# A change to a kernel

A Trainium2 kernel in raw Bass. Each change is traced through the code before it is run; then its result is given, and at the end why.

## The inputs

From the reference program:

~~~python
D_MODEL = 1024
BATCH = 1
SEQ = 1024
DEPTH = 2
DEC_BATCH = 8
DEC_SEQ = 4
PAST_LEN = 4096
PAGE_SIZE = 128
N_A_LAYERS = DEPTH // 2
N_B_LAYERS = DEPTH - N_A_LAYERS
D_CONV = D_MODEL
CONV_A_WIDTH = 31
HEAD_DIM = 64
N_HEADS = D_MODEL // HEAD_DIM
D_FF = ((8 * D_MODEL // 3 + 127) // 128) * 128
FFN_CONV_WIDTH = 3
Q_BLOCK = 128
SB_BIAS_INIT = -6.0
EPS = 1e-6
kernel_name = "yoco_conformer_stickbreaking_step"
_drawn_inputs = setup_inputs
def setup_inputs(seed: int = 0) -> dict:
    key = jax.random.key(seed)
    ks = iter(jax.random.split(key, 40))
    f32 = jnp.float32
    n_pages = PAST_LEN // PAGE_SIZE
    n_used = DEC_BATCH * n_pages
    n_pool = n_used + max(n_used // 4, 1)
    hd = N_HEADS * HEAD_DIM
    def nrm(shape, scale):
        return jax.random.normal(next(ks), shape, f32) * scale
    def gain(shape):
        return 1.0 + nrm(shape, 0.02)
    x_prompt = nrm((BATCH, SEQ, D_MODEL), 1.0)
    x_sample = nrm((DEC_BATCH, DEC_SEQ, D_MODEL), 1.0)
    state_conv_a = nrm((N_A_LAYERS, DEC_BATCH, CONV_A_WIDTH - 1, D_CONV), 0.5)
    state_ffn_conv = nrm((DEPTH, DEC_BATCH, FFN_CONV_WIDTH - 1, D_FF), 1.0)
    cache_k = nrm((n_pool, PAGE_SIZE, N_HEADS, HEAD_DIM), 1.0)
    cache_v = nrm((n_pool, PAGE_SIZE, N_HEADS, HEAD_DIM), 1.0)
    perm = jax.random.permutation(next(ks), n_pool)
    page_table = perm[:n_used].reshape(DEC_BATCH, n_pages).astype(jnp.int32)
    return {
        'x_prompt': x_prompt,
        'x_sample': x_sample,
        'state_conv_a': state_conv_a,
        'state_ffn_conv': state_ffn_conv,
        'cache_k': cache_k,
        'cache_v': cache_v,
        'page_table': page_table,
        'norm_mix_pre': gain((DEPTH, D_MODEL)),
        'norm_mix_post': gain((DEPTH, D_MODEL)),
        'norm_ffn_pre': gain((DEPTH, D_MODEL)),
        'norm_ffn_post': gain((DEPTH, D_MODEL)),
        'conv_w_glu': nrm((N_A_LAYERS, D_MODEL, 2 * D_CONV), D_MODEL ** -0.5),
        'conv_b_glu': nrm((N_A_LAYERS, 2 * D_CONV), 0.02),
        'conv_w_dw': nrm((N_A_LAYERS, CONV_A_WIDTH, D_CONV), CONV_A_WIDTH ** -0.5),
        'conv_b_dw': nrm((N_A_LAYERS, D_CONV), 0.02),
        'conv_ln_g': gain((N_A_LAYERS, D_CONV)),
        'conv_ln_b': nrm((N_A_LAYERS, D_CONV), 0.02),
        'conv_w_out': nrm((N_A_LAYERS, D_CONV, D_MODEL), D_CONV ** -0.5),
        'conv_b_out': nrm((N_A_LAYERS, D_MODEL), 0.02),
        'kv_norm': gain((D_MODEL,)),
        'w_k': nrm((D_MODEL, hd), D_MODEL ** -0.5),
        'w_v': nrm((D_MODEL, hd), D_MODEL ** -0.5),
        'w_q': nrm((N_B_LAYERS, D_MODEL, hd), D_MODEL ** -0.5),
        'w_o': nrm((N_B_LAYERS, hd, D_MODEL), hd ** -0.5),
        'sb_bias': SB_BIAS_INIT + nrm((N_B_LAYERS, N_HEADS), 0.1),
        'ffn_w_gate': nrm((DEPTH, D_MODEL, D_FF), D_MODEL ** -0.5),
        'ffn_w_up': nrm((DEPTH, D_MODEL, D_FF), D_MODEL ** -0.5),
        'ffn_w_dw': nrm((DEPTH, FFN_CONV_WIDTH, D_FF), FFN_CONV_WIDTH ** -0.5),
        'ffn_w_down': nrm((DEPTH, D_FF, D_MODEL), D_FF ** -0.5),
    }
def setup_inputs(seed=0):
    import zlib
    import numpy as np
    out = dict(_drawn_inputs(seed))
    spreads = {}
    factors = {'norm_ffn_post': 3.723, 'kv_norm': 2.83}
    for name, (base, spread) in spreads.items():
        noise = np.random.default_rng([zlib.crc32(name.encode()), seed]).standard_normal(out[name].shape)
        drawn = base * np.exp(spread * noise) if base else spread * noise
        out[name] = __import__('jax').numpy.asarray(drawn.astype(out[name].dtype))
    for name, factor in factors.items():
        out[name] = (out[name] * factor).astype(out[name].dtype)
    return out
~~~

## The kernel

This version passes the check below. Parts that the changes do not touch are left out, as marked.

~~~python
from contextlib import ExitStack
import concourse.bass as bass
from concourse import mybir
F32 = mybir.dt.float32
F32R = mybir.dt.float32r
I32 = mybir.dt.int32
ALU = mybir.AluOpType
ACT = mybir.ActivationFunctionType
ds = bass.ds
P = 128
D = 1024
KB = D // P
NP = 1024
DB, DQ = 8, 4
NS = DB * DQ
T = NP + NS
TT = NP // P
# ... lines 18 to 20 left out
ST = CW - 1
# ... lines 22 to 26 left out
NH = T // 2
HP1 = NP - NH
CH = [(0, 352), (352, 352), (704, 352)]
CW2 = NH // 2
(V_MIX_PRE, V_MIX_POST, V_FFN_PRE, V_FFN_POST, V_BGLU, V_BDW, V_LNG, V_LNB, V_BOUT, V_KV, V_DW) = (
    0, 2, 4, 6, 8, 10, 11, 12, 13, 14, 15)
NV = V_DW + CW
RING = 2
PE_TAPS = (10, 10, 10, 10, 10, 10, 10, 16)
EV = 16
# ... lines 37 to 39 left out
def yoco_step(nc, ins, outs):
# ... lines 41 to 47 left out
    ROW = 4 * T
    H_AT, AR_AT = base, base + KB * ROW
    WT_AT = AR_AT + 30 * ROW
    TB_AT = WT_AT + 6 * 4096
    SM_AT = TB_AT + 4 * ROW
    small = [SM_AT]
    def at(name, shape, dt, offset):
        return nc.alloc_sbuf_tensor_at(name, shape, dt, offset=offset)
# ... lines 56 to 62 left out
    hT = at("hT", [P, KB, T], F32, H_AT)
    xh = at("xh", [P, KB, T], F32R, AR_AT)
    xl = at("xl", [P, KB, T], F32R, AR_AT + 8 * ROW)
# ... lines 66 to 69 left out
    srow = at("srow", [120, 2, D], F32, AR_AT + 18 * ROW)
    WIN = ST + NP + 2
    UW = WIN + DB * (ST + DQ)
    UP = (UW + 7) // 8 * 8
    u = [at(f"u{j}", [P, UP], F32, O2 + j * 4 * UP) for j in range(2)]
    stA = at("stA", [P, KB, DB * ST], F32, O2 + 8 * UP)
# ... lines 76 to 80 left out
    def bench(name, n, shape=(P, NH)):
        return at(name, list(shape), F32, TB_AT + n * SL)
    xl32 = at("xl32", [P, KB, T], F32, AR_AT + 8 * ROW)
    frow0 = at("frow0", [19, FF], F32, AR_AT + 20 * ROW)
    junk = [at(f"junk{j}", [P, D], F32, TB_AT + 4096 * j) for j in range(2)]
# ... lines 86 to 104 left out
    tok = [at(f"tok{j}", [P, 5, P], F32, TB_AT + 2 * SL + j * 2560) for j in range(2)]
    aT = at("aT", [P, KB, T], F32, H_AT)
# ... lines 107 to 142 left out
    spot[0] = max(spot[0], AR_AT + 16 * ROW)
    kr = [stack(f"kr{j}", [P, D]) for j in range(KR)]
    vr = [stack(f"vr{j}", [P, D]) for j in range(VR - 2)] + late[1]
    kp, qp, vp = ([stack(f"{n}0", sh), late[0][i]] for i, (n, sh) in enumerate((("kp", [P, NP]), ("qp", [P, NP]), ("vp", [P, TT, P]))))
    assert spot[0] <= AR_AT + 30 * ROW, spot[0] - AR_AT - 30 * ROW
    rest = [at(f"rest{hh}", [P, 512], F32, TB_AT + 12416 + hh * 2048) for hh in range(2)]
    beta = [at(f"beta{hh}", [P, 512], F32, TB_AT + 4224 + hh * 2048) for hh in range(2)]
    wq = [at(f"wq{hh}", [P, 512], F32, TB_AT + 8320 + hh * 2048) for hh in range(2)]
    wt = [at(f"wt{hh}", [P, 512], F32, TB_AT + hh * 2048) for hh in range(2)]
# ... lines 152 to 154 left out
    later = at("later", [P, 512], F32, WT_AT + 6144)
    sq = [at(f"sq{k}", [P, T], F32, AR_AT + (8 + k) * ROW) for k in range(KB)]
    raw = [at(f"raw{j}", [P, KB, P], F32, WT_AT + j * 4096) for j in range(RING)]
    whi = [at(f"whi{j}", [P, KB, P], F32R, WT_AT + 8192 + j * 4096) for j in range(RING)]
    wlo = [at(f"wlo{j}", [P, KB, P], F32R, WT_AT + 16384 + j * 4096) for j in range(RING)]
    tmp = [at(f"tmp{j}", [P, T], F32, TB_AT + j * ROW) for j in range(2)]
    acc = at("acc", [P, T], F32, TB_AT + 2 * ROW)
    sig = at("sig", [P, T], F32, TB_AT)
    val = at("val", [P, T], F32, TB_AT + ROW)
    diag0 = at("diag0", [P, 10, P], F32, TB_AT + 2 * ROW)
# ... lines 165 to 171 stand in the diff
    CV = TB_AT + 8 * GP
    cv = [at(f"cv{j}", [P, NH], F32, CV + j * 4 * NH) for j in range(2)]
    gel = at("gel", [P, NH], F32, CV + 8 * NH)
    assert CV + 12 * NH <= TB_AT + 6 * SL
    ident = tiny("ident", [P, P])
    mean1 = tiny("mean1", [P, P])
    rs_x = at("rs_x", [P, NH], F32, small[0])
    om = tiny("om", [P, 256])
    oc = tiny("oc", [P, DB, HD])
    wz = at("wz", [P, KB, EV], F32, small[0] - 3072)
    ring_e = [acc1, rs_x]
# ... lines 183 to 187 left out
    vec = tiny("vec", [P, KB, NV])
# ... lines 189 to 194 left out
    with ExitStack() as ctx:
        PS = ctx.enter_context(nc.psum_tensor("PS", [P, 8, 512], F32))
        def sem(name):
            return ctx.enter_context(nc.semaphore(name))
# ... lines 199 to 201 left out
        x_sq, x_rt, x_rs, x_dg, x_sp, st_pe, st_a = (sem(f"load_{x}") for x in (
# ... lines 203 to 206 left out
        w_hi, w_lo, w_used = sem("weights_hi_made"), sem("weights_lo_made"), sem("weights_used")
        ps_a = sem("psum_read_act")
        n_sq, n_mean, n_rt, n_rs = (sem(f"norm_{x}") for x in ("squares", "mean", "root", "scale"))
# ... lines 210 to 212 left out
        n_t, n_hi, n_lo = sem("scaled"), sem("scaled_hi"), sem("scaled_lo")
        p_t, p_h = sem("post_scaled"), sem("residual_added")
        tr_pe, tr_v = sem("transposed"), sem("transposes_read_dve")
        g_sig, g_ev, g_u, g_win, g_dg, g_tap, g_cin, g_cv, g_tr, g_tre, g_dve, g_out, g_of, g_ut = (sem(f"glu_{x}") for x in (
            "sigmoid", "value_copied", "u", "window_states", "diagonals", "tap_sums", "tap_sums_copied", "conv", "state_transposed",
            "state_read", "vector_step", "state_stored", "state_buffer_free", "state_gathered"))
        g_z, g_wz, g_fa, g_sd = (sem(f"glu_{x}") for x in ("neighbours_added", "paired_taps", "first_taps", "samples_summed"))
        l_m, l_xc, l_t, l_dg, l_rs, l_z, l_sq = (sem(f"ln_{x}") for x in ("mean", "centred", "scaled", "diagonal", "scale_spread", "sums_cleared", "squares_paired"))
        f_cv, f_gel, f_p, f_hi, f_lo, f_v, f_st, f_ft = (sem(f"ffn_{x}") for x in (
            "conv", "gelu", "product", "product_hi", "product_lo", "vector_step", "rows_transposed", "rows_read"))
# ... lines 223 to 244 left out
        block = ctx.enter_context(nc.Block())
# ... lines 246 to 248 left out
        def ps(s, c, w):
            return PS[:, 3 * s + c, 0:w]
        first, uses, at_t, released, done_by = {}, {}, 0, [], {"act": 0, "dve": 0, "gate": 0}
        ffn_order = [f"{x}{{0}}{h}" for h in (0, 1) for x in ("up", "down")]
        for name in (["glu", "out00", "out01"] + [x.format(0) for x in ffn_order] + ["kv0", "kv1", "q0", "q1", "out10", "out11"]
# ... lines 254 to 257 left out
            for by in {"glu": [], "out": ["act"] * 8, "up": ["gate" if name[-1] == "0" else "act", "dve"] * FB, "down": ["act"] * 8, "kv": ["act"] * 16,
# ... lines 259 to 272 left out
        def load_tile(sp, t, b, src, nb):
            sp.wait_ge(w_lo, t + 1)
# ... lines 275 to 277 left out
        def split_hi(act, t, turn, b):
            act.wait_ge(w_raw[b], 16 * (turn + 1))
            act.wait_ge(w_used, t + 1)
            nc.scalar.copy(whi[b][:], raw[b][:]).then_inc(w_hi, 1)
        def split_lo(dve, t, b):
            dve.wait_ge(w_hi, t + 1)
            nc.vector.tensor_tensor(wlo[b][:], raw[b][:], whi[b][:].bitcast(F32), ALU.subtract).then_inc(w_lo, 1)
        def product(pe, t, b, s, nb, k0, hi, lo, chunks, start, stop, split=None):
            pe.wait_ge(w_lo, t + 3)
            for k in range(nb):
                if split is not None:
                    pe.wait_ge(n_lo, KB * split + k + 1)
                for wt, x in ((whi, hi), (whi, lo), (wlo, hi)):
                    for c, (c0, w) in enumerate(chunks):
                        mm = nc.tensor.matmul(ps(s, c, w), wt[b][:, k, :], x[:, k0 + k, c0:c0 + w],
                                              start=start and k == 0 and wt is whi and x is hi,
                                              stop=stop and k == nb - 1 and wt is wlo)
            mm.then_inc(w_used, 1)
        vec_rows = [(V_MIX_PRE, A["norm_mix_pre"], 2), (V_MIX_POST, A["norm_mix_post"], 2),
# ... lines 297 to 301 left out
        def load_sp(sp):
# ... lines 303 to 308 left out
            sp.wait_ge(x_sp, 2)
# ... lines 310 to 317 left out
        def load_pool(pool):
            for t, v in ((ident, 0.0), (mean1, 1.0 / D), (std, 1.0), (eps, EPS), (eps_k, EPS * 2.0 ** -20), (ssum, 1.0)):
# ... lines 320 to 325 left out
            nc.gpsimd.affine_select(out=ident[:], in_=ident[:], compare_op=ALU.not_equal, fill=1.0, base=0,
# ... lines 327 to 331 left out
        def load_pe(pe):
            def turned(t):
                n = P if t < TT else NS
                pe.wait_ge(ld_x[t], 16)
                if X_AFTER[t] is not None:
                    pe.wait_ge(tr_v, X_AFTER[t] + 1)
                for k in range(KB):
                    mm = nc.tensor.transpose(PS[:, X_BANK[t] + k // 4, (k % 4) * P:(k % 4) * P + n],
                                             xtok[0:n, t, k * P:(k + 1) * P], ident[0:n, 0:n])
                mm.then_inc(tr_pe, 1)
            def scales(part):
                pe.wait_ge(x_dg, part + 1)
                pe.wait_ge(tr_v, (1, EARLY)[part])
                if part == 0:
                    pe.wait_ge(g_wz, 1)
                for c in (2 * part, 2 * part + 1):
                    mm = nc.tensor.matmul(PS[:, 4 + c, 0:CW2], mean1[:], spread[:, CW2 * c:CW2 * c + CW2], start=True, stop=True)
                mm.then_inc(x_sp, 1)
# ... lines 350 to 353 left out
            for k in range(KB):
                mm = nc.tensor.transpose(PS[:, 4, k * NV:(k + 1) * NV], vrow[:, k * P:(k + 1) * P], ident[0:NV, 0:NV])
            mm.then_inc(st_pe, 1)
# ... lines 357 to 361 left out
        def load_act(act):
            for r, src, n in vec_rows:
                act.dma_start(vrow[r:r + n, :], src).then_inc(ld_v, 16)
            act.wait_ge(cst, 2)
            table("sqrt_and_others")
            for t in range(TT + 1):
                n = P if t < TT else NS
                act.wait_ge(ld_x[t], 16)
                if t >= 2:
                    act.wait_ge(x_sq, t - 1)
                nc.scalar.activation(junk[t % 2][0:n, :], xtok[0:n, t, :], ACT.Square, accum_out=ssum[0:n, t:t + 1]).then_inc(x_sq, 1)
                for a, b in ((0, EARLY), (EARLY, TT + 1)):
# ... lines 374 to 385 stand in the diff
                dve.wait_ge(tr_pe, t + 1)
                j = X_BANK[t]
                nc.vector.tensor_copy(hT[:, :, t * P:t * P + n],
                                      PS[:, j:j + 2, :].rearrange("p c (a n) -> p (c a) n", a=4)[:, :, 0:n]).then_inc(tr_v, 1)
            def inverse_roots(part, a, b):
                dve.wait_ge(x_rt, part + 1)
                nc.vector.reciprocal(std[:, a:b], std[:, a:b]).then_inc(x_rs, 1)
                dve.wait_ge(x_rs, part + 1)
                full_ = min(b, TT)
                ins_ = nc.vector.tensor_tensor(spread[:, a * P:full_ * P].rearrange("p (t n) -> p t n", n=P),
                                               bass.AP(ident, 0, [(P, P), (0, full_ - a), (1, P)]),
                                               bass.AP(std, a, [(10, P), (1, full_ - a), (0, P)]), ALU.mult)
                if b > TT:
                    ins_ = nc.vector.tensor_scalar(spread[:, NP:T], ident[:, 0:NS], std[:, TT:TT + 1], None, ALU.mult)
                ins_.then_inc(x_dg, 1)
            dve.wait_ge(cst, 2)
            for t in range(EARLY):
                turned(t)
            dve.wait_ge(st_pe, 1)
            nc.vector.tensor_copy(vec[:, :, :], PS[:, 4, 0:KB * NV].rearrange("p (k v) -> p k v", k=KB)).then_inc(g_wz, 1)
            inverse_roots(0, 0, EARLY)
            turned(EARLY)
            turned(EARLY + 1)
            dve.wait_ge(g_wz, 1)
            nc.vector.tensor_tensor(wz[:, :, 0:EV - 1], vec[:, :, V_DW:V_DW + 2 * EV - 2:2], vec[:, :, V_DW + 1:V_DW + 2 * EV - 2:2], ALU.add)
            nc.vector.tensor_copy(wz[:, :, EV - 1], vec[:, :, V_DW + CW - 1]).then_inc(g_wz, 1)
# ... lines 412 to 428 stand in the diff
            for m in range(1, KB):
                load_tile(sp, 2 * m, 0, cols(w_glu, KB + m), KB)
                load_tile(sp, 2 * m + 1, 1, cols(w_glu, m), KB)
        def glu_pe(pe):
# ... lines 433 to 439 stand in the diff
                if m >= 1:
                    pe.wait_ge(g_cin, m)
                for j in range(PE_TAPS[m]):
                    a = EV - PE_TAPS[m] + j
                    mm = nc.tensor.matmul(PS[:, 6, :], diag(m, j), pair_sums(m)[:, a:a + 512], start=j == 0, stop=j == PE_TAPS[m] - 1)
                mm.then_inc(g_tap, 1)
            def states(m):
                pe.wait_ge(g_ut, m + 1)
                if m >= 1:
                    pe.wait_ge(g_tre, m)
                else:
                    pe.wait_ge(f_ft, 1)
                nc.tensor.transpose(PS[0:ST, 7, 0:P], ut[:, 0:ST], ident[:, :])
                for j in range(2):
                    mm = nc.tensor.transpose(PS[0:120, 7, (j + 1) * P:(j + 2) * P],
                                             ut[:, ST + 120 * j:ST + 120 * j + 120], ident[:, :])
                mm.then_inc(g_tr, 1)
            def state_rows(r):
                pe.wait_ge(ld_s, 48)
                if r == 1:
                    pe.wait_ge(st_a, 1)
                for k in range(4 * r, 4 * r + 4):
                    for j in range(2):
# ... lines 463 to 472 stand in the diff
                if m == 0:
                    pe.wait_ge(st_a, 2)
                    ffn_rows_pe(pe, 0, frow0, 7)
                if m == KB - 1:
                    ln_pe_mean(pe, 0, KB - 2)
                taps(m)
                if m + 1 < KB:
                    gate_or_value(m + 1, 1)
                states(m)
        def table(name):
            nc.scalar.preload_act_table_set(name)
        def windows(m):
            return u[m % 2][:, WIN:UW].rearrange("p (b w) -> p b w", b=DB)
        def diag(m, j):
            if m % 2 == 0:
                return diag0[:, j, :]
            if j >= 14:
                return diag0[:, j - 14, :]
            return diag1[:, j, :] if j < 6 else diag2[:, j - 6, :]
        def second(m, n0, n1):
# ... lines 493 to 510 stand in the diff
                    act.wait_ge(g_u, m)
                for c, (c0, w) in enumerate(CH):
                    ins_ = nc.scalar.activation(sig[:, c0:c0 + w], ps(0, c, w), ACT.Sigmoid, bias=vec[:, m, V_BGLU + 1:V_BGLU + 2])
                ins_.then_inc(g_sig, 1)
            def value(m):
                act.wait_ge(w_used, 2 * m + 4)
                if m >= 1:
                    act.wait_ge(g_u, m)
                for c, (c0, w) in enumerate(CH):
                    ins_ = nc.scalar.activation(val[:, c0:c0 + w], ps(1, c, w), ACT.Identity, bias=vec[:, m, V_BGLU:V_BGLU + 1])
                ins_.then_inc(g_ev, 1)
            def tails(m):
# ... lines 523 to 526 left out
                nc.scalar.copy(ut[:, 0:ST], u[m % 2][:, NP:NP + ST])
                nc.scalar.copy(ut[:, ST:ST + DB * ST].rearrange("p (b s) -> p b s", b=DB),
                               windows(m)[:, :, DQ:DQ + ST]).then_inc(g_ut, 1)
            def first_taps(m):
                us = u[m % 2]
                if m < KB - 1:
                    act.wait_ge(g_sd, m + 1)
                    nc.scalar.activation(mT[:, m, NP:T], mT[:, m, NP:T], ACT.Identity, bias=vec[:, m, V_BDW:V_BDW + 1])
                else:
                    act.wait_ge(g_u, m + 1)
                    act.wait_ge(g_cv, m)
                    act.wait_ge(g_tap, m)
                nc.scalar.activation(second(m, 0, 513), us[:, 0:1025:2], ACT.Copy, scale=vec[:, m, V_DW:V_DW + 1]).then_inc(g_fa, 1)
                nc.scalar.activation(mT[:, m, 0:NP:2], us[:, 1:1024:2], ACT.Copy, scale=vec[:, m, V_DW + 1:V_DW + 2]).then_inc(g_fa, 1)
            def taps_out(m):
                act.wait_ge(g_tap, m + 1)
                if m == KB - 1:
                    act.wait_ge(g_cv, m)
                nc.scalar.activation(mT[:, m, 1:NP:2], PS[:, 6, :], ACT.Identity, bias=vec[:, m, V_BDW:V_BDW + 1]).then_inc(g_cin, 1)
            def states_out(m):
                act.wait_ge(g_tr, m + 1)
                if m >= 1:
# ... lines 549 to 572 stand in the diff
                if m + 1 < KB:
                    gate(m + 1)
                    split_hi(act, 2 * m + 4, m + 2, 0)
                if m == 0:
                    act.wait_ge(f_st, 1)
# ... lines 578 to 586 stand in the diff
                states_out(m)
                if m + 2 < KB:
                    states_in(m + 2)
        def glu_pool(pool):
            for m in range(KB):
                pool.wait_ge(g_tre, m + 1)
                pool.dma_start(oc_p[0, 0][:, m * P:(m + 1) * P], ustg[0:ST, 0, :]).then_inc(g_out, 16)
                for j in range(2):
                    pool.dma_start(oc_s[0].rearrange("b s d -> (b s) d")[120 * j:120 * j + 120, m * P:(m + 1) * P],
                                   ustg[:, j + 1, :]).then_inc(g_out, 16)
                pool.wait_ge(g_out, 48 * (m + 1))
                pool.sem_inc(g_of, 1)
        def glu_dve(dve):
            steps = [0]
            def then(ins_):
                steps[0] += 1
                ins_.then_inc(g_dve, 1)
            def own(n=0):
                dve.wait_ge(g_dve, steps[0] - n)
            def samples(m, prods):
                win = bass.AP(u[m % 2], WIN, [(UP, P), (ST + DQ, DB), (1, DQ), (1, CW)])
                wv = bass.AP(vec, m * NV + V_DW, [(KB * NV, P), (0, DB), (0, DQ), (1, CW)])
                dve.wait_ge(g_win, m + 1)
                dve.wait_ge(g_u, m + 1)
                then(nc.vector.tensor_tensor(prods.rearrange("p (b q w) -> p b q w", b=DB, q=DQ), win, wv, ALU.mult))
                own()
                smp = mT[:, m, NP:T]
# ... lines 614 to 616 left out
                else:
                    then(red)
                    own()
                    nc.vector.tensor_scalar(smp, smp, vec[:, m, V_BDW:V_BDW + 1], None, ALU.add).then_inc(g_sd, 1)
            split_lo(dve, 2, 0)
            for m in range(KB):
# ... lines 623 to 625 left out
                if m >= 2:
                    dve.wait_ge(g_tap, m - 1)
                    dve.wait_ge(g_ut, m - 1)
                nc.vector.tensor_tensor(us[:, ST:ST + NP], val[:, 0:NP], sig[:, 0:NP], ALU.mult)
                nc.vector.tensor_tensor(windows(m)[:, :, ST:ST + DQ], val[:, NP:T].rearrange("p (b q) -> p b q", b=DB),
                                        sig[:, NP:T].rearrange("p (b q) -> p b q", b=DB), ALU.mult).then_inc(g_u, 1)
                if m < KB - 1:
                    split_lo(dve, 2 * m + 3, 1)
# ... lines 634 to 637 left out
                if m == KB - 1:
                    dve.wait_ge(g_tap, m)
# ... lines 640 to 642 left out
                def tap_into(d, src, w):
                    then(nc.vector.scalar_tensor_tensor(out=d, in0=src, scalar=w, in1=d, op0=ALU.mult, op1=ALU.add))
                def weight(tap):
                    return vec[:, m, V_DW + tap:V_DW + tap + 1]
                n = EV - PE_TAPS[m]
                for a in range(EV):
                    paired = a - (EV - 1 - n)
# ... lines 650 to 657 left out
                    if 2 <= a < EV - 1:
                        own(1)
                    if 1 <= a < EV - 1:
                        tap_into(odd, us[:, 2 * a + 1:2 * a + 1024:2], weight(2 * a + 1))
                    if 0 <= paired < n:
# ... lines 663 to 667 left out
                        tap_into(both, pair_sums(m)[:, paired:paired + 512], wz[:, m, paired:paired + 1])
                    if a == 5 and 2 * m + 4 < first["out00"] + 2:
                        split_lo(dve, 2 * m + 4, 0)
# ... lines 671 to 676 left out
                nc.vector.scalar_tensor_tensor(out=odd, in0=odd, scalar=vec[:, m, V_BDW:V_BDW + 1], in1=even[:, 0:512],
                                               op0=ALU.add, op1=ALU.add).then_inc(g_cv, 1)
            samples(KB - 1, sig[:, 0:NS * CW])
        PARTS = ((0, P), (P, P), (2 * P, P), (3 * P, P), (4 * P, NH - 4 * P))
# ... lines 681 to 713 left out
        def ln_act_mean(act):
            act.wait_ge(l_m, 2)
            nc.scalar.copy(two(mean_h1[:]), PS[:, 2:4, 0:CW2]).then_inc(l_mc, 1)
        def ln_act_root(act, half, q):
# ... lines 718 to 720 left out
            nc.scalar.activation(std[0:w, 5 * half + 4:5 * half + 5], PS[0:w, bank, 4:5], ACT.Sqrt, bias=eps_k[0:w, 0:1],
                                 scale=2.0 ** -20).then_inc(n_rt, 1)
        def ln_dve_centre(dve, half, s0):
# ... lines 724 to 734 left out
            for k in range(KB):
                block = two(mT[:, k, cols_])
                mean = PS[:, 0:2, 0:CW2] if half == 0 else two(mean_h1[:])
                nc.vector.tensor_tensor(block, block, mean, ALU.subtract).then_inc(l_xc, 1)
# ... lines 739 to 743 left out
        def ln_dve_spread(dve, half, q):
# ... lines 745 to 752 left out
            nc.vector.tensor_scalar(spread[:, half * NH + 4 * P:half * NH + NH], ident[:, 0:w], std[:, 5 * half + 4:5 * half + 5], None,
                                    ALU.mult).then_inc(l_dg, 1)
        def ln_dve_scale(dve, half, k0, k1):
            dve.wait_ge(l_rs, 1 + half)
            cols_ = slice(half * NH, half * NH + NH)
            def low(k):
                dve.wait_ge(n_hi, KB * (1 + half) + k + 1)
                nc.vector.tensor_tensor(xl[:, k, cols_], xl32[:, k, cols_], xh[:, k, cols_].bitcast(F32),
                                        ALU.subtract).then_inc(n_lo, 1)
            for k in range(k0, k1):
                block = mT[:, k, cols_].rearrange("p (c w) -> p c w", c=2)
                nc.vector.tensor_tensor(block, block, PS[:, 4 + 2 * half:6 + 2 * half, 0:CW2], ALU.mult).then_inc(l_t, 1)
# ... lines 765 to 767 left out
        def ln_act(act, half, k0, k1):
            cols_ = slice(half * NH, half * NH + NH)
            for k in range(k0, k1):
                act.wait_ge(l_t, KB * half + k + 1)
                nc.scalar.activation(xl32[:, k, cols_], mT[:, k, cols_], ACT.Silu, bias=vec[:, k, V_LNB:V_LNB + 1],
                                     scale=vec[:, k, V_LNG:V_LNG + 1]).then_inc(n_t, 1)
                act.wait_ge(n_t, KB * (1 + half) + k + 1)
                nc.scalar.copy(xh[:, k, cols_], xl32[:, k, cols_]).then_inc(n_hi, 1)
        def set_free(pe, use):
            if use >= 3:
                by, done = released[use - 3]
                pe.wait_ge({"act": ps_a, "dve": f_p, "gate": f_g}[by], done)
# ... lines 780 to 785 left out
        def two(ap):
            return ap.rearrange("p (c w) -> p c w", c=2)
        def half_product(pe, t, use, hi, lo, nb=KB, k0=0, start=True, stop=True, made=None, split=CW2, kw=0, used=True):
            if start:
                set_free(pe, use)
            pe.wait_ge(w_lo, t + 3)
            s = 2 * (use % 3)
            for k in range(nb):
                if made is not None:
                    pe.wait_ge(n_lo, KB * made + k + 1)
# ... lines 796 to 800 left out
            if used:
                mm.then_inc(w_used, 1)
# ... lines 803 to 830 left out
        def root(act, kind, n, dst):
            c = CHAIN.index((kind, n))
            act.wait_ge(c_mean, c + 1)
            nc.scalar.activation(two(dst[:]), PS[:, 6:8, 0:CW2], ACT.Sqrt, bias=eps[:, 0:1]).then_inc(c_rt, 1)
# ... lines 835 to 849 left out
        def square_h(act, w, k, half, ring, post=None):
# ... lines 851 to 854 left out
            nc.scalar.activation(ring[k % 2][:], hT[:, k, half * NH:half * NH + NH], ACT.Square).then_inc(h_sq, 1)
# ... lines 856 to 861 left out
        def post(dve, p, k, src, gain, rs_, half):
            nc.vector.scalar_tensor_tensor(out=src, in0=src, scalar=vec[:, k, gain:gain + 1], in1=rs_[:],
                                           op0=ALU.mult, op1=ALU.mult).then_inc(p_t, 1)
# ... lines 865 to 867 left out
        def x_scaled(dve, k, half, gain, rs_, lo32):
            nc.vector.scalar_tensor_tensor(out=lo32[:, k, :], in0=hT[:, k, half * NH:half * NH + NH],
                                           scalar=vec[:, k, gain:gain + 1], in1=rs_[:],
                                           op0=ALU.mult, op1=ALU.mult).then_inc(n_t, 1)
        def x_high(act, a, k, hi, lo32):
            act.wait_ge(n_t, KB * a + k + 1)
            nc.scalar.copy(hi[:, k, :], lo32[:, k, :]).then_inc(n_hi, 1)
        def x_low(dve, a, k, hi, lo, lo32):
            dve.wait_ge(n_hi, KB * a + k + 1)
            nc.vector.tensor_tensor(lo[:, k, :], lo32[:, k, :], hi[:, k, :].bitcast(F32), ALU.subtract).then_inc(n_lo, 1)
        def x_plain_high(act, a, k, half, p, gain, hi):
            act.wait_ge(p_h, KB * p + k + 1)
            nc.scalar.activation(hi[:, k, :], hT[:, k, half * NH:half * NH + NH], ACT.Copy, scale=vec[:, k, gain:gain + 1]).then_inc(n_hi, 1)
        def x_plain_low(dve, a, k, half, gain, hi, lo):
            dve.wait_ge(n_hi, KB * a + k + 1)
            nc.vector.scalar_tensor_tensor(out=lo[:, k, :], in0=hT[:, k, half * NH:half * NH + NH], scalar=vec[:, k, gain:gain + 1],
                                           in1=hi[:, k, :].bitcast(F32), op0=ALU.mult, op1=ALU.subtract).then_inc(n_lo, 1)
# ... lines 885 to 895 left out
        def out_pe(pe, layer, half):
            c0 = half * NH
# ... lines 898 to 911 left out
        def out_evac(act, layer, half, n):
# ... lines 913 to 917 left out
            if layer == 0:
                ins_ = nc.scalar.activation(dst, out2(use), ACT.Identity, bias=bias)
            else:
                ins_ = nc.scalar.copy(dst, out2(use))
            ins_.then_inc(ps_a, 1)
        def out_act0(act, layer):
            if layer == 1:
                for k in range(KB):
                    nc.scalar.copy(xh[:, k, 0:NH], aT[:, k, 0:NH]).then_inc(n_hi, 1)
            for n in range(KB):
                if layer == 1 and n <= 1:
                    for k in range(4 * n, 4 * n + 4):
                        nc.scalar.copy(xh[:, k, NH:T], aT[:, k, NH:T]).then_inc(n_hi, 1)
                t = first[f"out{layer}0"] + n
                act.wait_ge(w_used, t + 3)
# ... lines 933 to 942 left out
        def out_dve0(dve, layer):
            def attention_low(half, k0, k1):
                for k in range(k0, k1):
                    c = slice(half * NH, half * NH + NH)
                    dve.wait_ge(n_hi, KB * (X_OUT[1] + half) + k + 1)
                    nc.vector.tensor_tensor(xl[:, k, c], aT[:, k, c], xh[:, k, c].bitcast(F32), ALU.subtract).then_inc(n_lo, 1)
# ... lines 949 to 961 left out
            if layer == 1:
                dve.sem_inc(n_t, 2 * KB)
        BLOCKS_IN = ((), (0,), (1, 2), (3, 4), (5,), (6, 7), (), ())
        LOWS_IN = ((), (), (), (), (0, 1), (), (2, 3, 4), (5, 6, 7))
        def out_act1(act, layer):
            p, w, a = 4 * layer, 4 * layer, X_FFN[layer]
            def block(k):
                square_h(act, w, k, 0, sqh, p)
                x_plain_high(act, a, k, 0, p, V_FFN_PRE + layer, xfh)
            table("sqrt_and_others")
            for n in range(KB):
                t = first[f"out{layer}1"] + n
                act.wait_ge(w_used, t + 3)
# ... lines 975 to 981 left out
        def out_dve1(dve, layer):
            p, w, a = 4 * layer, 4 * layer, X_FFN[layer]
            gain = V_MIX_POST + layer
            def block(k):
                post(dve, p, k, moA[:, k, :], gain, rs_m, 0)
            def low(k):
                x_plain_low(dve, a, k, 0, V_FFN_PRE + layer, xfh, xfl)
# ... lines 989 to 1005 left out
            dve.sem_inc(n_t, KB)
# ... lines 1007 to 1039 left out
        def up_act(act, layer, half):
# ... lines 1041 to 1046 left out
            for f in range(FB):
                F = FB * (2 * layer + half) + f
                t, use, g = t0 + 2 * f, u0 + 2 * f, gx[f % 2]
                act.wait_ge(w_used, t + 3)
# ... lines 1051 to 1075 left out
                nc.scalar.copy(p_hi(f), p_full(f)).then_inc(f_hi, 1)
        def up_dve(dve, layer, half):
            t0, u0 = first[f"up{layer}{half}"], uses[f"up{layer}{half}"]
            p = 4 * layer + 1 + half
            def then(ins_):
                conv_steps[0] += 1
                ins_.then_inc(f_v, 1)
            def own(n=0):
                dve.wait_ge(f_v, conv_steps[0] - n)
            def low(f):
                dve.wait_ge(f_hi, FB * (2 * layer + half) + f + 1)
                nc.vector.tensor_tensor(p_lo(f), p_full(f), p_hi(f).bitcast(F32), ALU.subtract).then_inc(f_lo, 1)
# ... lines 1088 to 1093 left out
            for f in range(FB):
# ... lines 1095 to 1105 left out
                if half == 0:
                    dve.wait_ge(w_used, t + 3)
# ... lines 1108 to 1154 left out
                dve.wait_ge(w_used, t + 4)
                nc.vector.tensor_tensor(two(p_full(f)), two(gel[:]), out2(u0 + 2 * f + 1), ALU.mult).then_inc(f_p, 1)
# ... lines 1157 to 1203 left out
        def down_act(act, layer, half):
# ... lines 1205 to 1209 left out
            for i in range(3 * KB):
# ... lines 1211 to 1213 left out
                act.wait_ge(w_used, t + 3)
                next_hi(act, t)
                if i % 3 == 2:
# ... lines 1217 to 1221 left out
                    if keep:
                        gain = vec[:, n, V_FFN_POST + 1:V_FFN_POST + 2]
                        nc.scalar.activation(two(dst), out2(u0 + n), ACT.Copy, scale=gain).then_inc(ps_a, 1)
                    else:
                        nc.scalar.copy(two(dst), out2(u0 + n)).then_inc(ps_a, 1)
# ... lines 1227 to 1271 left out
        def up_pool(pool, layer, half):
            if half == 1:
                pool.wait_ge(n_lo, KB * (X_FFN[layer] + 2))
# ... lines 1275 to 1338 left out
        def evac_turned(act, i, use, scale=1.0):
# ... lines 1340 to 1343 left out
            nc.scalar.activation(two(kbuf[i % 2][:]), out2(use), ACT.Copy, scale=scale).then_inc(ps_a, 1)
        def kv_act(act, half):
            if half == 0:
                parts_stored(act, 0, 1)
            for n in range(2 * KB):
# ... lines 1349 to 1353 left out
                act.wait_ge(w_used, t + 3)
# ... lines 1355 to 1391 left out
        def kv_pool(pool, half):
            for n in range(2 * KB):
                i = 16 * half + n
                if half == 0 and n == 0:
                    pool.wait_ge(w_used, first["kv0"] + 2)
# ... lines 1397 to 1400 left out
                if half == 1 and n == 0:
                    pool.wait_ge(w_used, first["kv1"] + 2)
# ... lines 1403 to 1409 left out
                if half == 1 and 1 <= n <= KB:
                    pool.dma_start(h_dram[:, n - 1, :], hT[:, n - 1, :]).then_inc(h_kept, 16)
# ... lines 1412 to 1437 left out
        def new_gates_act(act):
            act.wait_ge(s_bias, 1)
            act.wait_ge(s_n, 1)
            nc.scalar.activation(restn[:], PS[:, 6, 0:NS], ACT.Sigmoid, bias=nb[:], scale=-1.0).then_inc(s_na, 1)
            nc.scalar.activation(betan[:], PS[:, 6, 0:NS], ACT.Sigmoid, bias=pb[:]).then_inc(s_na, 1)
        def q_act(act, half):
            for n in range(KB):
                t, use = first[f"q{half}"] + n, uses[f"q{half}"] + n
                act.wait_ge(w_used, t + 3)
# ... lines 1447 to 1452 left out
        def q_dve(dve, half):
            step = [0]
            def then(ins_):
                step[0] += 1
                ins_.then_inc(s_nv, 1)
            def own():
                dve.wait_ge(s_nv, step[0])
            def small_cleared():
                dve.wait_ge(w_used, first["q1"] + 2)
                nc.vector.tensor_scalar(nsb[:], sbias[:], -1.0, None, ALU.mult).then_inc(a_nb, 1)
# ... lines 1463 to 1466 left out
            def queries_placed():
                own()
                dve.wait_ge(s_in, 48)
                for hh in range(2):
                    for e in range(2):
                        dst = bass.AP(qst, HD * hh * QSW + 32 * e + DQ * (2 * e + hh), [(QSW, HD), (256, DB), (64, 4), (1, DQ)])
                        src = bass.AP(qTs, HD * hh * PAIRS * NS + NS * e, [(PAIRS * NS, HD), (DQ, DB), (2 * NS, 4), (1, DQ)])
                        ins_ = nc.vector.tensor_copy(dst, src)
                        if hh == 1 and e == 1:
                            ins_.then_inc(s_q, 1)
                        else:
                            then(ins_)
            def rows_named():
# ... lines 1480 to 1491 left out
                nc.vector.tensor_scalar(nb[:], pb[:], -1.0, None, ALU.mult).then_inc(s_bias, 1)
            def new_weights():
# ... lines 1494 to 1500 left out
                nc.vector.tensor_tensor(bass.AP(wnb, 0, [(DB * NS, P), (NS + DQ, DB), (1, DQ)]),
                                        betan[:].rearrange("p (b j) -> p b j", b=DB),
                                        rn[:].rearrange("p (b j) -> p b j", b=DB)[:, :, 1:DQ + 1], ALU.mult).then_inc(s_nw, 1)
# ... lines 1504 to 1538 left out
        def q_done(eng):
            eng.wait_ge(w_used, first["out10"] + 2)
        def w_o_split(eng):
            eng.wait_ge(w_lo, first["out10"] + 4)
# ... lines 1543 to 1599 left out
        def smp_in_sp(sp):
            sp.wait_ge(w_used, first["q1"] + 2)
# ... lines 1602 to 1604 left out
            sp.dma_start(kTs[:], k_dram[:, :, NP:T].rearrange("a p t -> p a t")).then_inc(s_in, 16)
            sp.dma_start(qTs[:], q_dram[:, :, NP:T].rearrange("a p t -> p a t")).then_inc(s_in, 16)
# ... lines 1607 to 1633 left out
        def mix_begin_sp(sp):
            sp.wait_ge(w_used, first["q0"] + 2)
# ... lines 1636 to 1796 left out
        def mix_act(act):
            def page_copied(x):
# ... lines 1799 to 1802 left out
                nc.scalar.copy(kt[:, 0:4, m * P:(m + 1) * P], PS[:, turn_bank("page", x, 0), :].rearrange("p (a s) -> p a s", a=4)).then_inc(s_ka, 1)
            def page_rests(c):
# ... lines 1805 to 1807 left out
                nc.scalar.activation(rests[:], PS[:, 2, :], ACT.Sigmoid, bias=nb[:], scale=-1.0).then_inc(s_g, 1)
# ... lines 1809 to 1812 left out
            def page_weights_placed(c):
# ... lines 1814 to 1816 left out
                nc.scalar.copy(wT[c % 2][:], PS[:, turn_bank("pages", c), :].rearrange("p (m r) -> p m r", m=CP)).then_inc(t_read, 1)
            def prompt_rests(u):
# ... lines 1819 to 1822 left out
                for hh in range(2):
# ... lines 1824 to 1826 left out
                    nc.scalar.activation(rest[hh][:, 0:w], PS[:, 4 + hh, 0:w], ACT.Sigmoid,
                                         bias=nsb[:, h:h + 1], scale=-1.0).then_inc(a_sg, 1)
# ... lines 1829 to 1837 left out
            def prompt_weights_placed(u, hh):
# ... lines 1839 to 1844 left out
                nc.scalar.copy(wt[hh][:, 0:w], PS[:, turn_bank("prompt", u, hh), 0:w]).then_inc(t_read, 1)
# ... lines 1846 to 1867 left out
        def mix_dve(dve):
# ... lines 1869 to 1874 left out
            def page_remainders(c):
# ... lines 1876 to 1883 left out
                nc.vector.tensor_tensor_scan(backwards(rems, RSW, at0, 512), backwards(rests, 512, 0, 512),
                                             bass.AP(zero, 0, [(1, P), (0, 512)]), rems[:, at0 + 512:at0 + 513], ALU.mult, ALU.max).then_inc(s_r, 1)
            def page_weights(c):
# ... lines 1887 to 1891 left out
                nc.vector.tensor_tensor(ws[:], betas[:], rems[:, at0 + 1:at0 + 513], ALU.mult).then_inc(s_w, 1)
            def own_heads(b):
# ... lines 1894 to 1896 left out
                nc.vector.tensor_tensor(om[:].rearrange("p (h d) -> p h d", d=HD), PS[:, 3, 0:256].rearrange("p (h d) -> p h d", d=HD),
                                        bass.AP(ownh, 0, [(4, P), (1, 4), (0, HD)]), ALU.mult).then_inc(s_o, 1)
# ... lines 1899 to 1903 left out
            def prompt_remainders(u):
                pr, i, kc = ATT[u]
                w, c0 = keys_of(i, kc), r_col(i, kc)
                for hh in range(2):
# ... lines 1908 to 1913 left out
                    nc.vector.tensor_tensor_scan(backwards(rem[hh], RW, c0, w), backwards(rest[hh], 512, 0, w),
                                                 floor, rem[hh][:, c0 + w:c0 + w + 1], ALU.mult, ALU.max).then_inc(a_r, 1)
            def prompt_weights(u, hh):
                pr, i, kc = ATT[u]
                w, c0 = keys_of(i, kc), r_col(i, kc)
# ... lines 1919 to 1924 left out
                nc.vector.tensor_tensor(wq[hh][:, 0:w], beta[hh][:, 0:w], rem[hh][:, c0 + 1:c0 + 1 + w],
                                        ALU.mult).then_inc(a_w, 1)
# ... lines 1927 to 1976 left out
        def y_early_act(act, t):
# ... lines 1978 to 1982 left out
            nc.scalar.copy(dst[0:w, 0:512], PS[0:w, 6, :]).then_inc(y_a, 1)
# ... lines 1984 to 2000 left out
        def ffn_turned(j, k0, k1):
            c0, w = PARTS[j]
# ... lines 2003 to 2028 left out
        def end_dve(dve):
# ... lines 2030 to 2034 left out
            for j, (dst, _, w) in enumerate(Y_ROWS[4:8] + Y_ROWS[9:10]):
# ... lines 2036 to 2038 left out
                nc.vector.scalar_tensor_tensor(out=rows, in0=PS[0:w, b:b + 2, :], scalar=std[0:w, j:j + 1], in1=rows,
                                               op0=ALU.mult, op1=ALU.add).then_inc(y_f, 1)
# ... lines 2041 to 2089 left out
        def _(pe):
            pe.sem_inc(w_used, 2)
# ... lines 2092 to 2142 left out
        def _(dve):
            dve.sem_inc(w_lo, 2)
# ... lines 2145 to 2167 left out
        def _(pool):
# ... lines 2169 to 2176 left out
            pool.wait_ge(w_used, first["q1"] + 2)
# ... lines 2178 to 2184 left out
            pool.wait_ge(n_lo, KB * (X_OUT[1] + 2))
            pool.dma_start(hT[:], h_dram).then_inc(h_back, 16)
# ... lines 2187 to 2210 left out
~~~

## The check

Each version is built for the chip and then run in the instruction-level simulator with its race detector on. The run must end, and the outputs must be finite and agree with the reference within bounds. A version can fail by a data race, a semaphore race, a deadlock, NaN or inf, wrong values, a read of memory that it has not written, or a refusal by the build. The simulator fills memory that was never written with NaN and refuses most reads of bytes that still belong to an earlier tile.

## Change 1, to the kernel above

~~~diff
--- before.py
+++ after.py
@@ -165,7 +165,7 @@
     diag1 = at("diag1", [P, 6, P], F32, TB_AT + 2 * ROW + 5120)
     diag2 = at("diag2", [P, 8, P], F32, O2 + 8 * UP + 7680 + 1536 + 1088)
     spread = at("spread", [P, T], F32, TB_AT + 2 * ROW)
-    rs = at("rs", [P, T], F32, TB_AT + 3 * ROW)
+    rs = at("rs", [P, T], F32, TB_AT)
     GW = 2 + HP1 + DB * 6
     GP = (GW + 7) // 8 * 8
     gx = [at(f"gx{j}", [P, GP], F32, TB_AT + j * 4 * GP) for j in range(2)]
@@ -374,12 +374,25 @@
                     if t == b - 1:
                         act.wait_ge(x_sq, b)
                         nc.scalar.activation(std[:, a:b], ssum[:, a:b], ACT.Sqrt, bias=eps_k[:, 0:1], scale=2.0 ** -30).then_inc(x_rt, 1)
+            def scales_out(part):
+                act.wait_ge(x_sp, part + 1)
+                c = slice(part * NH, part * NH + NH)
+                nc.scalar.copy(two(rs[:, c]), PS[:, 4 + 2 * part:6 + 2 * part, 0:CW2]).then_inc(x_rt, 1)
+            scales_out(0)
             table("sigmoid_and_others")
-            for b in range(2):
-                split_hi(act, b, 0, b)
+            split_hi(act, 0, 0, 0)
+            scales_out(1)
+            act.wait_ge(g_wz, 2)
             for k in range(KB):
                 act.wait_ge(n_t, k + 1)
                 nc.scalar.copy(xh[:, k, :], xl32[:, k, :]).then_inc(n_hi, 1)
+                if k == 0:
+                    split_hi(act, 1, 0, 1)
+                if 2 <= k <= 6:
+                    diagonals(act, 0, 2 * k - 4, 2 * k - 2)
+                if k == 5:
+                    state_rows_out(act, 0)
+            state_rows_out(act, 1)
         def load_dve(dve):
             def turned(t):
                 n = P if t < TT else NS
@@ -412,17 +425,19 @@
             for t in range(EARLY + 2, TT + 1):
                 turned(t)
             inverse_roots(1, EARLY, TT + 1)
-            dve.wait_ge(x_sp, 2)
-            four = lambda ap: ap.rearrange("p (c w) -> p c w", c=4)
+            dve.wait_ge(x_rt, 4)
             def low(k):
                 dve.wait_ge(n_hi, k + 1)
                 nc.vector.tensor_tensor(xl[:, k, :], xl32[:, k, :], xh[:, k, :].bitcast(F32), ALU.subtract).then_inc(n_lo, 1)
             for k in range(KB):
-                nc.vector.scalar_tensor_tensor(out=four(xl32[:, k, :]), in0=four(hT[:, k, :]), scalar=vec[:, k, V_MIX_PRE:V_MIX_PRE + 1],
-                                               in1=PS[:, 4:8, 0:CW2], op0=ALU.mult, op1=ALU.mult).then_inc(n_t, 1)
-                if k < 2:
-                    split_lo(dve, k, k)
-                if k >= 1:
+                nc.vector.scalar_tensor_tensor(out=xl32[:, k, :], in0=hT[:, k, :], scalar=vec[:, k, V_MIX_PRE:V_MIX_PRE + 1],
+                                               in1=rs[:], op0=ALU.mult, op1=ALU.mult).then_inc(n_t, 1)
+                if k == 0:
+                    split_lo(dve, 0, 0)
+                    low(0)
+                if k == 1:
+                    split_lo(dve, 1, 1)
+                if k >= 2:
                     low(k - 1)
             low(KB - 1)
         def glu_sp(sp):
@@ -433,7 +448,7 @@
             def gate_or_value(m, b):
                 if m >= 1:
                     pe.wait_ge((g_sig, g_ev)[b], m)
-                product(pe, 2 * m + b, b, b, KB, 0, xh, xl, CH, True, True, 0)
+                product(pe, 2 * m + b, b, b, KB, 0, xh, xl, CH, True, True)
             def taps(m):
                 pe.wait_ge(g_z, m + 1)
                 pe.wait_ge(g_dg, m + 1 if m < KB - 1 else KB + 1)
@@ -463,10 +478,27 @@
                         c0 = (k % 2) * 240 + j * 120
                         mm = nc.tensor.transpose(PS[:, 6 + k % 4 // 2, c0:c0 + 120], srow[:, j, k * P:(k + 1) * P], ident[0:120, 0:120])
                 mm.then_inc(st_pe, 1)
-            gate_or_value(0, 0)
-            state_rows(0)
-            gate_or_value(0, 1)
-            state_rows(1)
+            def first_pair():
+                def block(b, k):
+                    if k == 0:
+                        pe.wait_ge(w_lo, b + 3)
+                    if b == 0:
+                        pe.wait_ge(n_lo, k + 1)
+                    for wt, x in ((whi, xh), (whi, xl), (wlo, xh)):
+                        for c, (c0, w) in enumerate(CH):
+                            mm = nc.tensor.matmul(ps(b, c, w), wt[b][:, k, :], x[:, k, c0:c0 + w],
+                                                  start=k == 0 and wt is whi and x is xh, stop=k == KB - 1 and wt is wlo)
+                    if k == KB - 1:
+                        mm.then_inc(w_used, 1)
+                for k in range(KB + 2):
+                    if k < KB:
+                        block(0, k)
+                    if k >= 2:
+                        block(1, k - 2)
+                    if k in (4, 6):
+                        state_rows(k // 2 - 2)
+            pe.wait_ge(x_rt, 4)
+            first_pair()
             for m in range(KB):
                 if m + 1 < KB:
                     gate_or_value(m + 1, 0)
@@ -493,18 +525,25 @@
             return mT[:, KB - 1, n0:n1] if m < KB - 1 else u[(m + 1) % 2][:, n0:n1]
         def pair_sums(m):
             return second(m, 520, 520 + 527)
+        def diagonals(act, m, j0, j1):
+            if m >= 2:
+                act.wait_ge(g_tap, m - 1 if j0 == 0 else m)
+            for j in range(j0, j1):
+                a = EV - PE_TAPS[m] + j
+                ins_ = nc.scalar.activation(diag(m, j), ident[:], ACT.Copy, scale=wz[:, m, a:a + 1])
+            if j1 == min(14, PE_TAPS[m]) or j0 == 14:
+                ins_.then_inc(g_dg, 1)
+        def state_rows_out(act, r):
+            act.wait_ge(st_pe, r + 2)
+            for j in range(2):
+                k = 4 * r + 2 * j
+                ins_ = nc.scalar.copy(stA[:, k:k + 2, :], PS[:, 6 + j, 0:480].rearrange("p (k v) -> p k v", k=2))
+            ins_.then_inc(st_a, 1)
         def glu_act(act):
             def states_in(m):
                 if m >= 2:
                     act.wait_ge(g_cv, m - 1)
                 nc.scalar.copy(windows(m)[:, :, 0:ST], stA[:, m, :].rearrange("p (b s) -> p b s", b=DB)).then_inc(g_win, 1)
-            def diagonals(m, j0=0, j1=14):
-                if m >= 2:
-                    act.wait_ge(g_tap, m - 1 if j0 == 0 else m)
-                for j in range(j0, min(j1, PE_TAPS[m])):
-                    a = EV - PE_TAPS[m] + j
-                    ins_ = nc.scalar.activation(diag(m, j), ident[:], ACT.Copy, scale=wz[:, m, a:a + 1])
-                ins_.then_inc(g_dg, 1)
             def gate(m):
                 act.wait_ge(w_used, 2 * m + 3)
                 if m >= 1:
@@ -549,24 +588,14 @@
                     act.wait_ge(g_of, m)
                 nc.scalar.copy(ustg[0:ST, 0, :], PS[0:ST, 7, 0:P])
                 nc.scalar.copy(ustg[:, 1:3, :], PS[0:120, 7, P:3 * P].rearrange("p (j n) -> p j n", j=2)).then_inc(g_tre, 1)
-            def state_rows_out(r):
-                act.wait_ge(st_pe, r + 2)
-                for j in range(2):
-                    k = 4 * r + 2 * j
-                    ins_ = nc.scalar.copy(stA[:, k:k + 2, :], PS[:, 6 + j, 0:480].rearrange("p (k v) -> p k v", k=2))
-                ins_.then_inc(st_a, 1)
-            act.wait_ge(g_wz, 2)
-            for m in range(2):
-                diagonals(m)
-            gate(0)
-            split_hi(act, 2, 1, 0)
-            state_rows_out(0)
-            value(0)
-            split_hi(act, 3, 1, 1)
-            state_rows_out(1)
             act.wait_ge(st_a, 2)
             for m in range(2):
                 states_in(m)
+            split_hi(act, 2, 1, 0)
+            gate(0)
+            value(0)
+            split_hi(act, 3, 1, 1)
+            diagonals(act, 1, 0, 10)
             for m in range(KB):
                 tails(m)
                 first_taps(m)
@@ -578,9 +607,9 @@
                     nc.scalar.copy(fT[:, :, :], PS[:, 7, 0:19 * FB].rearrange("p (f r) -> p f r", f=FB)).then_inc(f_ft, 1)
                 taps_out(m)
                 if m + 2 < KB:
-                    diagonals(m + 2)
+                    diagonals(act, m + 2, 0, min(14, PE_TAPS[m + 2]))
                 if m == KB - 2:
-                    diagonals(KB - 1, 14, 16)
+                    diagonals(act, KB - 1, 14, 16)
                 if m + 1 < KB:
                     value(m + 1)
                     split_hi(act, 2 * m + 5, m + 2, 1)
~~~

### Trace

1. Hunks in order.
 - `rs` moves from `TB_AT + 3 * ROW` to `TB_AT`.
 - `load_act` gains `scales_out` (PSUM banks 4-7 to `rs`, increments `x_rt`). The tile splits are spread out, and slices of `diagonals` and both `state_rows_out` calls are added.
 - `load_dve` waits `x_rt` 4 and reads `rs` instead of PSUM. `split_lo` and `low` are reordered.
 - `product` in `gate_or_value` drops its `split` argument.
 - `first_pair` interleaves weight tiles 0 and 1 in banks 0-5 with `state_rows` in banks 6-7.
 - `diagonals` and `state_rows_out` move out of `glu_act`, and `diagonals` takes explicit bounds.
 - `glu_act` runs `states_in` first, then `split_hi(2)`, `gate(0)`, `value(0)`, `split_hi(3)`, `diagonals(1)`.
 - The loop's `diagonals` calls get the new signature.

2. Bytes of the new `rs`. T = 1056 and ROW = 4224, so `rs` covers TB_AT+0..4224. `junk0` covers 0..4096 and `junk1` 4096..8192, so both overlap it. Can a Square still be writing junk? Both are written on ScalarE only, and `act.wait_ge(x_sq, b)` with b = TT+1 = 9 comes before the second Sqrt, hence before `scales_out(0)`. All nine Squares have completed. `sig` has the same bytes. `gate(0)` writes it after ScalarE waited `n_t` 8, which marks the last VectorE read of `rs`. `val` starts at ROW, clear of `rs`. Closed on both ends.

3. `x_rt` values. The two Sqrts give 1 and 2, and `scales_out` gives 3 and 4, all on ScalarE, whose queue the Trainium skill (PSUM page) calls strict FIFO. `inverse_roots` waits 1 and 2, which the Sqrts meet first. VectorE and TensorE wait 4. No second engine is shown incrementing it.

4. Does `scales_out(0)` hold up what it waits for? `x_sp` 1 comes from `scales(0)`, needing `x_dg` 1, `tr_v` 1 and `g_wz` 1, which rest on the first Sqrt and on transposes. `scales(1)` needs `x_dg` 2, from the second Sqrt. Both Sqrts precede `scales_out(0)`. `split_hi(0)` stands before `scales_out(1)` and needs `w_raw[0]` 16 and `w_used` 1. The latter is met by `pe.sem_inc(w_used, 2)`. If tile 0's load follows `sp.wait_ge(x_sp, 2)`, that still needs nothing from later ScalarE work. No cycle.

5. Bank hand-over. `scales_out(0)` reads banks 4-5, and `scales_out(1)` reads 6-7, each `[P,2,264]` into `two(rs[:, c])` of the same shape. `first_pair` writes banks 0-2 (`block(0,..)`), 3-5 (`block(1,..)`) and 6-7 (`state_rows`). Before it stands `pe.wait_ge(x_rt, 4)`, so the ScalarE reads of 4-7 are finished. Banks that `turned` leaves for VectorE are covered by `block(0,0)` waiting `n_lo` 1, because VectorE runs every `turned` first. The two open accumulation groups use different banks, and the transposes use others again, so no start flag clears a live partial sum.

6. VectorE and ScalarE ping-pong.
 - k = 0: VectorE raises `n_t` to 1, `split_lo(0)` waits `w_hi` 1 (issued before ScalarE's loop), and `low(0)` waits `n_hi` 1. ScalarE copies `xh` block 0, then runs `split_hi(1)`.
 - k = 1: `n_t` becomes 2 and `split_lo(1)` waits `w_hi` 2, already issued.
 - k = 2: the scaled block, then `low(1)`. k = 5: `low(4)` waits `n_hi` 5. k = 7: `low(6)`. After the loop comes `low(7)`.

 Every k is done once and in order, so `n_lo` k+1 names the right block. `w_lo` goes 2, 3, 4, matching `b + 3`.

7. Could ScalarE's `state_rows_out(0)` at k = 5 deadlock? It waits `st_pe` 2, raised after TensorE trip 4: `block(0,4)` needs `n_lo` 5, hence `n_hi` 5, issued at ScalarE's k = 4. VectorE at its k = 5 needs only `n_hi` 5. `block(1,2)` needs `w_lo` 4. `state_rows(0)` needs `ld_s` 48; the line issuing that load is left out, and nothing printed ties it to later work. `state_rows(1)` at trip 6 needs `n_lo` 7 (`n_hi` 7, from ScalarE's k = 6, after `state_rows_out(0)`) and `st_a` 1. ScalarE's final `state_rows_out(1)` waits `st_pe` 3. The chain ends.

8. Removed split in `product`. For m ≥ 1 no `n_lo` wait remains. `block(0,7)` waits `n_lo` 8 on TensorE before any of these products, and `low` itself followed `n_hi`. `block(1,k)` runs after `block(0,k)`. All `xh` and `xl` blocks are covered.

9. `diag0` against `spread`. Both start at TB_AT+8448, and `spread` is read by `scales`. ScalarE's first `diagonals(act, 0, 0, 2)` at k = 2 follows `act.wait_ge(x_sp, 2)`. It reads `wz` after `g_wz` 2. Slices 0-2, 2-4, 4-6, 6-8, 8-10 write all ten. Only j1 = 10 = min(14, 10) increments `g_dg`, to 1. `diagonals(act, 1, 0, 10)` gives 2. For m = 7, bounds 0-14 and 14-16 each increment, giving 9 = KB+1 as `taps` waits. `diag1` ends at 2·ROW+8192, below 4·ROW.

10. Earlier `stA` and window writes. `stA` is written after `st_pe` 2 or 3. `states_in(0)` and `states_in(1)` keep `act.wait_ge(st_a, 2)` before them. They lose the wait on `w_used` 4 through `value(0)`, but that guards `xh`, `xl` and weights, which stay live through later m while `u` is used, so they cannot share bytes with `u`. Whether some load-time buffer sits at O2 is left out; `x_sp` 2, `g_wz` 2 and `st_pe` 2 or 3 stand before these writes.

11. Weights in `glu_act`. `split_hi(2)` waits `w_used` 3, raised by `block(0,7)`, the last reader of `whi[0]` and `wlo[0]`. `block(1,..)` uses slot 1. `split_hi(3)` waits 4, raised by `block(1,7)`. `gate(0)` waits 3 and reads banks 0-2 while TensorE is in 3-5. TensorE re-enters 0-2 only after `g_sig` 1. `taps(0)` and `ffn_rows_pe` come after `st_a` 2.

12. New operands: ScalarE copies from PSUM to fp32 SBUF, and VectorE multiplies two SBUF operands of 1056 columns and a per-partition scalar from `vec`; both are legal. `two`, `diagonals` and `state_rows_out` are defined in the outer function before the engine blocks call them.

13. Nothing found stays open on the printed lines. The riskiest new access is `rs` over the junk buffers and later under `sig`; it closes with `act.wait_ge(x_sq, b)` and `act.wait_ge(n_t, k + 1)`. The forecast is that the version passes, with residual risk in the unseen load lines and address definitions.

Verdict before the run: it passes the check (chance of passing: 86 in 100).

### Result

The version passed the check. It also gave the right result on a Trainium2 chip.

## Why change 1 passed

A near version failed with a data race:

~~~text
RaceCondition: Single-core race (core 0)
WRITE(diag0_183) without proper synchronization with prior op READ(rs_187) which is DVE instruction #33, but this WRITE is only synchronized with DVE instructions through #31.
Prior Instruction I-41753 : DVE TensorScalarPtr out=[dt.float32@xl32_61_set+7392:[[8448, 128], [1, 1056]]] in=[dt.float32@hT_49_set+7392:[[8448, 128], [1, 1056]], dt.float32@vec_205_set+322:[[368, 128], [1, 1]], dt.float32@rs_187_set:[[1056, 128], [1, 1056]]] op0=AluOpType.mult reverse0=False op1=AluOpType.mult reverse1=False apply_transpose=False is_tensor_scalar_addr=False is_scalar_tensor_tensor=True is_tensor_tensor_scan=False negate_second_output=False  update:S[scaled]++1
[cut]
~~~

From that version to this one:

~~~diff
--- before.py
+++ after.py
@@ -166,5 +166,5 @@
     diag2 = at("diag2", [P, 8, P], F32, O2 + 8 * UP + 7680 + 1536 + 1088)
     spread = at("spread", [P, T], F32, TB_AT + 2 * ROW)
-    rs = at("rs", [P, T], F32, TB_AT + 3 * ROW)
+    rs = at("rs", [P, T], F32, TB_AT)
     GW = 2 + HP1 + DB * 6
     GP = (GW + 7) // 8 * 8
~~~

The easiest break is ScalarE writing `diag0` while VectorE still reads `rs`. With `rs` at `TB_AT`, it fills bytes 0 to 4224 from `TB_AT`, while `diag0` fills 8448 to 13568: no common byte. The line `rs = at("rs", [P, T], F32, TB_AT)` keeps it right.

In the near version `rs` lay at `TB_AT + 3 * ROW`, bytes 12672 to 16896. Slices 8 and 9 of `diag0` (12544 to 13568) reach into it. `diagonals(act, 0, 2 * k - 4, 2 * k - 2)` writes them at k = 6, after `act.wait_ge(n_t, k + 1)` has asked for 7 only. The message's read writes `xl32` at offset 7392 = 7 * 1056, so it is the multiply for k = 7, which raises `n_t` to 8. ScalarE is ordered through #31 only, likely the k = 6 multiply, with `low(5)` between. The rule, from the message: a write needs an ordering after every earlier read of its bytes.

At the new place, `junk` is finished before `scales_out(0)`, by `act.wait_ge(x_sq, b)` with b = 9, and `sig` is written only after ScalarE's loop has waited for `n_t` 8. Before the change VectorE took the scales from `PS[:, 4:8, 0:CW2]`, so `rs` was not read there.

The trace in hindsight. The forecast was right. Step 2 decided it: it gave `rs` bytes 0 to 4224 and closed `junk` and `sig`. Step 9 put `diag0` at 8448, which clears `rs`, but set it against `spread` only. The pair `rs` and `diag0`, and what the old address would have done at k = 6, was never put as a question. Step 7 on the load behind `ld_s` and step 10 on the buffers at O2 rested on left-out lines; the pass settles both for the simulator, and the chip run gave the right result.

To carry over. When a change moves writes of one buffer into a loop where another engine still reads a second buffer, compare the byte ranges of the two and check that the wait before each write covers the last trip's read, not just that trip's.
